# Modulated transformer block: windowed attention, latent attention and mixture of experts

A Trainium2 kernel in Tile, and a series of changes to it. Each change is traced through the code, then its result is given.

The kernel works on eight 128-row latent tiles (0 to 7) and two context tiles (8 and 9). A first loop over `w_mod` forms shift and scale rows; `front` normalises and modulates each tile, `trans` transposes it on TensorE, and `proj` multiplies it by split-precision input weights into PSUM banks of the tags "s", "x" and "m". `evac` then empties those banks into `va`, `ka`, `kr`, `ckv`, `cq` and `qa`, which feed a windowed attention with a sink, a second attention with up-projected keys, and the expert layers. Pools open and close as stacks on the two sides of SBUF. The framework orders reads and writes of each tile by code order and makes a new tile wait for the release of its slot.

## The inputs

The reference program's inputs, by name, type and shape:

~~~text
x: float32 [1, 1024, 1024]
c: float32 [1, 1024]
ctx: float32 [1, 256, 1024]
c_ctx: float32 [1024]
w_mod: float32 [1, 1024, 6144]
b_mod: float32 [1, 6144]
norm_attn: float32 [1, 1024]
norm_ffn: float32 [1, 1024]
w_in: float32 [1, 1024, 1440]
sink: float32 [1, 8]
q_norm: float32 [1, 384]
kv_norm: float32 [1, 256]
w_q_up: float32 [1, 384, 768]
w_kv_up: float32 [1, 256, 1024]
w_out: float32 [1, 1024, 1024]
w_router: float32 [1, 1024, 16]
w_gate: float32 [1, 16, 1024, 512]
w_up: float32 [1, 16, 1024, 512]
w_down: float32 [1, 16, 512, 1024]
norm_final: float32 [1024]
~~~

## The kernel

This version passes the check below. Parts that the changes do not touch are left out, as marked.

~~~python
from contextlib import ExitStack
import numpy as np
import concourse.bass as bass
import concourse.tile as tile
from concourse import mybir
from concourse._compat import with_exitstack
from concourse.masks import make_identity
F32 = mybir.dt.float32
F32R = mybir.dt.float32r
BF = mybir.dt.bfloat16
I32 = mybir.dt.int32
AF = mybir.ActivationFunctionType
OP = mybir.AluOpType
AX = mybir.AxisListType
PSUM = bass.MemoryType.PSUM
DRAM = bass.MemoryType.DRAM
D = 1024
S = 1024
CL = 256
NT = 8
NCT = 2
NK = NT + NCT
WIN = 1440
HA = 8
HB = 8
SC_A = 0.125
SC_B = 96 ** -0.5
NE = 16
CAP = 128
DFF = 512
EPS = 1e-6
NEG = -1e30
def f32(ap):
    return ap.bitcast(F32)
def row(src, off, n, parts):
    return bass.AP(tensor=src.tensor, offset=src.offset + off, ap=[[0, parts], [1, n]])
@with_exitstack
def tile_backbone(ctx: ExitStack, tc, x, c, ctxt, c_ctx, w_mod, b_mod, norm_attn, norm_ffn, w_in,
# ... lines 39 to 47 left out
    class Pool:
        def __init__(self, name, side="left", space=None):
            kw = dict(name=name, bufs=1, side=side, reuse_waits="tile")
            if space is not None:
                kw["space"] = space
            self.g = tc.tile_pool(**kw)
            self.p = self.g.__enter__()
        def tile(self, shape, dt, name, bufs=1, tag=None):
            return self.p.tile(shape, dt, name=name, tag=tag or name, bufs=bufs)
        def close(self):
            self.g.__exit__(None, None, None)
# ... lines 59 to 61 left out
    pe = nc.tensor
    def copy(eng, o, i, scale=None):
        if eng is act:
            if scale is None:
                act.activation(o, i, AF.Copy)
            else:
                act.activation(o, i, AF.Copy, scale=scale)
        else:
            eng.tensor_copy(o, i)
    def split(hi_eng, lo_eng, hi, lo, src):
        copy(hi_eng, hi, src)
        lo_eng.tensor_sub(lo, src, f32(hi))
    dram = Pool("dram", space=DRAM)
    h2d = dram.tile([S, D + NE], F32, "h2d")
    accd = dram.tile([S, D], F32, "accd")
    mixd = [dram.tile([D, 512], F32, f"mixd{i}") for i in range(2)]
    rcd = dram.tile([HA + HB, S], F32, "rcd")
    mrd = dram.tile([1, 2 * D], F32, "mrd")
    modd = dram.tile([4, D], F32, "modd")
    con = Pool("con")
    ident = con.tile([128, 128], F32, "ident")
    make_identity(nc, ident)
    identb = con.tile([128, 128], BF, "identb")
    dve.tensor_copy(identb, ident)
    vc = con.tile([128, 21], F32, "vc")
    cs = con.tile([128, 2, 8], F32, "cs")
    vr = con.tile([21, 128], F32, "vr")
# ... lines 89 to 92 left out
    sinkb = con.tile([128, HA], F32, "sinkb")
    nc.sync.dma_start(out=sinkb, in_=row(sink, 0, HA, 128))
    sink8 = con.tile([128, HA], F32, "sink8")
    ones = con.tile([128, 128], F32, "ones")
    dve.memset(ones, 1.0)
    neghalf = con.tile([128, 1], F32, "neghalf")
    pool.memset(neghalf, -0.5)
    def rstd_of(p, ss, n):
        r = p.tile([128, 1], F32, "rstd", bufs=4)
        pool.tensor_scalar(r, ss, 1.0 / n, EPS, op0=OP.mult, op1=OP.add)
        pool.tensor_tensor(out=r, in0=r, in1=neghalf, op=OP.pow)
        return r
    p1b = Pool("p1b", side="right")
    ckv = p1b.tile([128, NK, 256], F32, "ckv")
    kr = p1b.tile([128, NK, 32], F32, "kr")
    rb = p1b.tile([128, NT, 64], F32, "rb")
    cjunk = p1b.tile([128, 256], F32, "cjunk")
    p1a = Pool("p1a", side="right")
    p1c = Pool("p1c", side="right")
    cq = p1c.tile([128, NT, 384], F32, "cq")
    ra = p1c.tile([128, NT, 128], F32, "ra")
    qa = p1a.tile([128, NT, 512], F32, "qa")
    ka = p1a.tile([128, NK, 128], F32, "ka")
    va = p1a.tile([128, NK, 128], F32, "va")
    mq = p1a.tile([128, 3, 128], F32, "mq")
    mlr = p1b.tile([128, 2, 128], BF, "mlr")
    ph1 = Pool("ph1")
    shb = ph1.tile([128, D], F32, "shb")
    scb = ph1.tile([128, D], F32, "scb")
# ... lines 122 to 124 left out
    def bank(tag, shape=(128, 512)):
        return psa.tile(list(shape), F32, tag, bufs={"s": 3, "x": 2, "m": 3}[tag])
# ... lines 127 to 137 left out
    c4 = con.tile([128, 2, 16], F32R, "c4")
# ... lines 139 to 141 left out
    bsel = con.tile([1, 4], F32, "bsel")
    dve.memset(bsel, 0.0)
    dve.memset(bsel[:, 0:2], 1.0)
    sel = con.tile([4, 2], F32, "sel")
# ... lines 146 to 148 left out
    def load_x(t):
        xt = ph1.tile([128, D], F32, "xt", bufs=3)
        src = xr[t * 128:(t + 1) * 128] if t < NT else cr[(t - NT) * 128:(t - NT + 1) * 128]
        nc.sync.dma_start(out=xt, in_=src)
        xts[t] = xt
    rst = {}
    BIG = 4
    sjunk = ph1b.tile([128, D], BF, "sjunk")
    def stats(t):
        xt = xts[t]
        ss = ph1b.tile([128, 1], F32, "ss", bufs=3)
        act.activation(sjunk, xt, AF.Square, accum_out=ss)
        rst[t] = rstd_of(ph1b, ss, D)
    for n in range(4):
        pe.matmul(psm[n], bsel, brow[:, n * 512:(n + 1) * 512], start=True, stop=False)
    for k in range(8):
        wmh = wmp.tile([128, 2 * D], F32R, "wmh", bufs=2)
        wml = wmp.tile([128, 2 * D], F32R, "wml", bufs=2)
        for q in range(2):
            wm = wmp.tile([128, D], F32, "wm", bufs=6)
            nc.sync.dma_start(out=wm, in_=wmr[k * 128:(k + 1) * 128, q * D:(q + 1) * D])
            sl = slice(q * D, (q + 1) * D)
            split(act, dve, wmh[:, sl], wml[:, sl], wm)
            for w_ in (wmh, wml):
                for n in (2 * q, 2 * q + 1):
                    pe.matmul(psm[n], c4v[:, :, k], w_[:, n * 512:(n + 1) * 512], start=False,
                              stop=(k == 7 and w_ is wml))
    load_x(0)
    nc.sync.dma_start(out=scb, in_=row(norm_attn, 0, D, 128))
    def mod_finish():
        for n in (2, 0, 3, 1):
            copy((act, dve)[n // 2], mr[:, n * 512:(n + 1) * 512], psm[n])
        for n in range(2):
            for o in (D, 0):
                pb = bank("m")
                pe.matmul(pb, sel[:, 0:1].to_broadcast([4, 128]),
                          mr[:, o + n * 512:o + (n + 1) * 512], start=True, stop=True)
                sl = slice(n * 512, (n + 1) * 512)
                if o:
                    dve.scalar_tensor_tensor(scb[:, sl], pb, 1.0, scb[:, sl], op0=OP.add, op1=OP.mult)
                else:
                    act.activation(shb[:, sl], pb, AF.Copy)
            front(0, (n,))
    hT = {}
    def front(t, hs=None):
        if t == NT:
            nc.sync.dma_start(out=scb, in_=mrd[0:1, D:].to_broadcast([128, D]))
            nc.sync.dma_start(out=shb, in_=mrd[0:1, 0:D].to_broadcast([128, D]))
        if t not in rst:
            stats(t)
        xt, r = xts[t], rst[t]
        for sl in (slice(0, D),) if hs is None else [slice(512 * i, 512 * i + 512) for i in hs]:
            dve.scalar_tensor_tensor(xt[:, sl], xt[:, sl], r, scb[:, sl], op0=OP.mult, op1=OP.mult)
            (pool if hs is None else dve).tensor_add(xt[:, sl], xt[:, sl], shb[:, sl])
        hT[t] = xt
    def trans(t):
        h = hT[t]
        hb = ph1b.tile([128, 2, 8, 128], F32R, "hb", bufs=2)
        hh, hl = hb[:, 0], hb[:, 1]
        hT[t] = (h, hh, hl)
        for b in range(2):
            pt = bank("m").rearrange("p (a b) -> p a b", a=4)
            for j in range(4):
                kk = 4 * b + j
                pe.transpose(pt[:, j], h[:, kk * 128:(kk + 1) * 128], ident)
            split(act, dve, hh[:, 4 * b:4 * b + 4], hl[:, 4 * b:4 * b + 4], pt)
    def rope(dst, src, tab, w, nh, eng):
        n = w // 4
        t1 = ph1b.tile([128, 512], F32, "rt1")[:, :nh * w]
        t2 = ph1b.tile([128, 512], F32, "rt2")[:, :nh * w]
        s3 = src
        v = lambda a: a.rearrange("p (h w) -> p h w", w=w)
        dve.tensor_mul(v(t1), s3, tab[:, None, 0:w].to_broadcast([128, nh, w]))
        v5 = lambda a: a.rearrange("p h (a c n) -> p h a c n", a=2, c=2)
        s5 = v5(s3)
        t5 = v5(v(t2))
        sn = tab[:, w:2 * w].rearrange("p (a c n) -> p a c n", a=2, c=2)
        for cc in range(2):
            dve.tensor_mul(t5[:, :, :, cc], s5[:, :, :, 1 - cc],
                           sn[:, None, :, cc].to_broadcast([128, nh, 2, n]))
        eng.tensor_add(dst, v(t1), v(t2))
    def proj(ts, hook=None, lag=0):
        pss = []
        for t in ts:
            lat = t < NT
            groups = [(0, 512), (512, 512), (1024, 416)] if lat else [(512, 256), (1152, 288)]
            pss.append((groups, [bank(g) for g in (("s", "s", "s") if t % 2 == 0 else ("x", "x", "m"))[:len(groups)]]))
        for s in range(8 + lag * (len(ts) - 1)):
            if hook is not None:
                hook(s, pss)
            for j, (t, (groups, ps)) in enumerate(zip(ts, pss)):
                k = s - j * lag
                if not 0 <= k < 8:
                    continue
                h, hh, hl = hT[t]
                for m, (st, mv) in enumerate(((hh, wih), (hh, wil), (hl, wih))):
                    for (o, n), p in zip(groups, ps):
                        pe.matmul(p[:, :n], st[:, k], mv[k][:, o:o + n], start=(k == 0 and m == 0),
                                  stop=(k == 7 and m == 2))
        return [ps for _, ps in pss]
    def evac(t, ps):
        lat = t < NT
        pl = ph1b if lat else p1b
        kt = t + NCT if lat else t - NT
        pk = ps[1] if lat else ps[0]
        pz = ps[2] if lat else ps[1]
        act.activation(va[:, kt], pk[:, 128:256], AF.Copy)
        junk = ph1b.tile([128, 512], F32, "rt1") if lat else cjunk
        ss = pl.tile([128, 4], F32, "ss2", bufs=2)
        o = 128 if lat else 0
        act.activation(junk[:, 0:256], pz[:, o:o + 256], AF.Square, accum_out=ss[:, 0:1])
        rk = rstd_of(pl, ss[:, 0:1], 256)
        if lat:
            act.activation(junk[:, 0:256], pk[:, 256:512], AF.Square, accum_out=ss[:, 1:2])
            act.activation(junk[:, 256:384], pz[:, 0:128], AF.Square, accum_out=ss[:, 2:3])
            pool.tensor_add(ss[:, 3:4], ss[:, 1:2], ss[:, 2:3])
            rq = rstd_of(ph1b, ss[:, 3:4], 384)
            act.activation(cq[:, t, 0:256], pk[:, 256:512], AF.Copy, scale=rq)
            act.activation(cq[:, t, 256:384], pz[:, 0:128], AF.Copy, scale=rq)
        else:
            act.activation(ka[:, kt], pk[:, 0:128], AF.Copy)
            act.activation(kr[:, kt], pz[:, 256:288], AF.Copy)
        if t == NK - 1:
            return lambda: act.activation(ckv[:, kt], pz[:, o:o + 256], AF.Copy, scale=rk)
        act.activation(ckv[:, kt], pz[:, o:o + 256], AF.Copy, scale=rk)
        if lat:
            rope(qa[:, t].rearrange("p (h w) -> p h w", w=64),
                 ps[0].rearrange("p (h w) -> p h w", w=64), ra[:, t], 64, 8, pool)
            rope(ka[:, kt].rearrange("p (h w) -> p h w", w=64),
                 pk[:, 0:128].rearrange("p (h w) -> p h w", w=64), ra[:, t], 64, 2, pool)
            rope(kr[:, kt].rearrange("p (h w) -> p h w", w=32),
                 pz[:, 384:416].rearrange("p (h w) -> p h w", w=32), rb[:, t], 32, 1, dve)
    wih, wil = [], []
    wst_ = {}
    HW = WIN // 2
    def win_load(i):
        k, q = divmod(i, 2)
        wst_[i] = ph1b.tile([128, 768], F32, "wst", bufs=BIG, tag="big")[:, :HW]
        nc.sync.dma_start(out=wst_[i], in_=winr[k * 128:(k + 1) * 128, q * HW:(q + 1) * HW])
    def win_split(k):
        h_ = phw.tile([128, WIN], F32R, f"wih{k}")
        l_ = phw.tile([128, WIN], F32R, f"wil{k}")
        for q in range(2):
            sl = slice(q * HW, (q + 1) * HW)
            split(act, pool if q or not k else dve, h_[:, sl], l_[:, sl], wst_.pop(2 * k + q))
        wih.append(h_)
        wil.append(l_)
    def late_consts():
        pool.memset(mq, 0.0)
        pool.affine_select(out=mq[:, 0], in_=mq[:, 0], pattern=[[1, 128]], compare_op=OP.is_ge, fill=NEG,
                           base=0, channel_multiplier=-1)
        pool.affine_select(out=mq[:, 2], in_=mq[:, 2], pattern=[[-1, 128]], compare_op=OP.is_ge, fill=NEG,
                           base=0, channel_multiplier=1)
        dve.tensor_copy(mlr[:, 0], mq[:, 2])
        dve.tensor_copy(mlr[:, 1], mq[:, 0])
        dve.tensor_scalar(sink8, sinkb, 1.0 / SC_A, None, op0=OP.mult)
    win_load(0)
    win_load(1)
    load_x(1)
    win_load(2)
    win_load(3)
    stats(0)
# ... lines 311 to 314 left out
    trans(0)
    stats(1)
    win_load(4)
    win_load(5)
    win_split(1)
    win_load(6)
    win_load(7)
    LAG = 3
    nrow = cq.rearrange("p t e -> p (t e)")[0:1, 1536:1536 + D]
    def hook(s, pss):
        if 2 <= s < 8:
            win_split(s)
            for i in (2 * s + 4, 2 * s + 5):
                if i < 16:
                    win_load(i)
        if s == 0:
            front(1, (0, 1))
        if s == 2:
            trans(1)
        if s == 4:
            load_x(2)
            nc.sync.dma_start(out=nrow, in_=row(norm_attn, 0, D, 1))
            nc.sync.dma_start(out=ra, in_=rope_a)
            nc.sync.dma_start(out=rb, in_=rope_b)
            load_x(3)
        if s == 7:
            front(2)
        if s == 8:
            evac(0, pss[0][1])
            trans(2)
    ps01 = proj((0, 1), hook, LAG)
    for o in (0, D):
        for n in range(2):
            pb = bank("m", (1, 512))
            pe.matmul(pb, sel[:, 1:2], mr[:, o + n * 512:o + (n + 1) * 512], start=True, stop=True)
            act.activation(mr[0:1, o + n * 512:o + (n + 1) * 512], pb, AF.Copy)
    dve.scalar_tensor_tensor(mr[0:1, D:], mr[0:1, D:], 1.0, nrow, op0=OP.add, op1=OP.mult)
    nc.sync.dma_start(out=mrd, in_=mr[0:1, :])
    front(3)
    late_consts()
    for t in range(2, NK):
        ps = proj((t,), lambda k, pss, t=t: trans(t + 1) if k == 5 and t + 1 < NK else None)[0]
        if t == 2:
            evac(1, ps01[1])
        if t + 2 < NK:
            load_x(t + 2)
            front(t + 2, (0, 1) if t + 2 >= NT else None)
        if t == NK - 3:
            wqf = []
            for k in range(3):
                w = ph1b.tile([128, 768], F32, "wqf", bufs=BIG, tag="big")
                nc.sync.dma_start(out=w, in_=w_q_up.rearrange("l (k p) e -> p (l k) e", p=128)[:, k])
                wqf.append(w)
        last_ckv = evac(t, ps)
    phw.close()
    ph2 = Pool("ph2", side="right")
    wqh = ph2.tile([128, 3, 768], F32R, "wqh")
    wql = ph2.tile([128, 3, 768], F32R, "wql")
    cqh = ph2.tile([128, 3, S], F32R, "cqh")
    cql = ph2.tile([128, 3, S], F32R, "cql")
    for k in range(3):
        split(act, dve, wqh[:, k], wql[:, k], wqf[k])
    ph1b.close()
    ph1.close()
    qbp = Pool("qbp")
    qb = qbp.tile([128, NT, 768], F32, "qb")
    pk = Pool("pk")
    def finish_steps(pl, h, ou, e8):
        st = {}
        hh = h if e8 is not None else HA + h
        def s0():
            l8 = pl.tile([128, 8], F32, "l8", bufs=3)
            nc.scalar.dma_start(out=l8, in_=ou[64:65, :])
            st["l"] = l8
        def s1():
            l8 = st["l"]
            if e8 is not None:
                dve.tensor_add(l8, l8, e8)
            dve.reciprocal(l8, l8)
            nc.sync.dma_start(out=rcd[hh:hh + 1].rearrange("a (p j) -> (a p) j", j=8), in_=l8)
            r = pl.tile([64, S], F32, "rbc", bufs=1)
            nc.sync.dma_start(out=r, in_=rcd[hh:hh + 1].to_broadcast([64, S]))
            st["r"] = r
        def s2():
            for hf in range(2):
                sl = slice(512 * hf, 512 * hf + 512)
                pool.tensor_mul(ou[0:64, sl], ou[0:64, sl], st["r"][:, sl])
                nc.sync.dma_start(out=mixd[hf][hh * 64:(hh + 1) * 64, :], in_=ou[0:64, sl])
        return list(zip((1, 6, 13), (s0, s1, s2)))
    def finish_fast(pl, h, ou, hf):
# ... lines 405 to 407 left out
        def s0():
            pt = bank("m", (128, 4))
            for j in range(4):
                pe.matmul(pt[:, j:j + 1], ou[64:65, o + j * 128:o + (j + 1) * 128], ones[64:65, 0:1],
                          start=True, stop=True)
            st["l"] = pl.tile([128, 4], F32, "lf", bufs=2)
            dve.reciprocal(st["l"], pt)
        def s1():
            pt = bank("m", (64, 512))
            for j in range(4):
                pe.matmul(pt[:, j * 128:(j + 1) * 128], st["l"][:, j:j + 1].to_broadcast([128, 64]), ident,
                          start=True, stop=True)
            dve.tensor_mul(ou[0:64, o:o + 512], ou[0:64, o:o + 512], pt)
            (pool if hf else nc.sync).dma_start(out=mixd[hf][hh * 64:(hh + 1) * 64, :], in_=ou[0:64, o:o + 512])
        return list(zip((2, 3), (s0, s1)))
    class Runner:
        def __init__(self):
            self.at = {}
            self.u = 0
        def add(self, u, f):
            self.at.setdefault(u, []).append(f)
        def run(self, units, emit_s, emit_pv, la):
            n = len(units)
            st = {}
            for u in range(n + la):
# ... lines 433 to 439 left out
                if u >= la:
                    emit_pv(u - la, units[u - la], st.pop(u - la))
            late = [f for u in sorted(self.at) for f in self.at[u]]
            self.at = {}
            return late
    PB = [3, 5]
    def softmax_parts(pl, ps, n, scale):
        pf = pl.tile([128, 512], F32, "pf", bufs=PB[0])
        ph = pl.tile([128, 512], F32R, "ph", bufs=PB[1])
        lo = pl.tile([128, 512], F32R, "pl", bufs=PB[1])
        act.activation(ph[:, :n], ps[:, :n], AF.Exp, scale=scale)
        act.activation(pf[:, :n], ps[:, :n], AF.Exp, scale=scale)
        return pf, ph, lo
    kst = [pk.tile([128, NK * 128], F32R, f"ks{g}") for g in range(2)]
    k1t = [pk.tile([65, NK * 128], F32R, f"k1{g}") for g in range(2)]
    vah = pk.tile([128, NK, 2, 130], F32R, "vah")
    vas = va.rearrange("p t (g d) -> p t g d", g=2)
    def va_prep(t0, t1):
        dve.tensor_copy(vah[:, t0:t1, :, 0:64], vas[:, t0:t1])
        pool.tensor_sub(vah[:, t0:t1, :, 66:130], vas[:, t0:t1], f32(vah[:, t0:t1, :, 0:64]))
    KG = ((2, 6), (6, 10), (0, 2))
    def ka_prep(g, t0, t1):
        n = (t1 - t0) * 128
        pt = bank("m")
        for t in range(t0, t1):
            pe.transpose(pt[:, (t - t0) * 128:(t - t0 + 1) * 128], ka[:, t], ident)
        sl = slice(t0 * 128, t1 * 128)
        pg, other = slice(64 * g, 64 * g + 64), slice(64 - 64 * g, 128 - 64 * g)
        act.activation(kst[g][pg, sl], pt[pg, :n], AF.Copy)
        if g:
            dve.tensor_copy(kst[g][other, sl], f32(kst[g][pg, sl]))
        dve.tensor_sub(kst[g][64:128, sl], pt[pg, :n], f32(kst[g][pg, sl]))
    def k1_prep(g):
        act.activation(k1t[g][0:64, :], f32(kst[g][0:64, :]), AF.Copy)
        act.activation(k1t[g][64:65, :], ones[0:1, 0:1].to_broadcast([1, NK * 128]), AF.Copy)
    QA, E8 = {}, {}
    FK, FB = 2, 4
    B2U = 0
    def prep_a(pair):
        g = pair // 2
        hs = (2 * pair, 2 * pair + 1)
        steps = []
        q2, ql, mx, nm = {}, {}, {}, {}
        def alloc():
            for h in hs:
                q2[h] = pk.tile([128, S], F32R, "q2", bufs=4)
                ql[h] = pk.tile([65, S], F32R, "ql", bufs=4)
                QA[h] = (q2[h], ql[h])
                mx[h] = pk.tile([128, 8, 2], F32, "mx", bufs=4)
            nm["v"] = pk.tile([128, 16], F32, "nm", bufs=2)
        steps.append(alloc)
        pts = {}
        def tr(b):
            pt = pts[b] = bank("m")
            for j in range(4):
                pe.transpose(pt[:, j * 128:(j + 1) * 128],
                             qa[:, 4 * b + j, pair * 128:(pair + 1) * 128], ident)
            act.activation(q2[hs[0]][0:64, b * 512:(b + 1) * 512], pt[0:64], AF.Copy)
        def tr2(b):
            act.activation(q2[hs[1]][64:128, b * 512:(b + 1) * 512], pts[b][64:128], AF.Copy)
        def tr3(b):
            pt = pts.pop(b)
            sl = slice(b * 512, (b + 1) * 512)
            for i, h in enumerate(hs):
                u, v = slice(64 * i, 64 * i + 64), slice(64 - 64 * i, 128 - 64 * i)
                dve.tensor_sub(ql[h][0:64, sl], pt[u], f32(q2[h][u, sl]))
                dve.tensor_copy(q2[h][v, sl], f32(q2[h][u, sl]))
        steps += [lambda: tr(0), lambda: tr2(0), lambda: tr3(0), lambda: tr(1), lambda: tr2(1), lambda: tr3(1), lambda: None]
        def mxc(h, t):
            pm = bank("m").rearrange("p (a b) -> p a b", a=2)
            for j in range(2):
                pe.matmul(pm[:, j], q2[h][0:64, (t + j) * 128:(t + j + 1) * 128], kst[g][0:64, 0:256],
                          start=True, stop=True)
            dve.tensor_reduce(out=mx[h][:, t:t + 2, 0], in_=pm, axis=AX.X, op=OP.max)
        def mxb(h, t):
# ... lines 515 to 519 left out
            junk = pk.tile([128, 384], F32, "mjunk")
# ... lines 521 to 529 left out
        def fin():
            for i, h in enumerate(hs):
                v = nm["v"][:, 8 * i:8 * i + 8]
                dve.tensor_max(v, mx[h][:, :, 0], mx[h][:, :, 1])
                dve.tensor_scalar(v, v, sink8[:, h:h + 1], -1.0, op0=OP.max, op1=OP.mult)
        def fin2():
            pt = bank("m")
            pe.transpose(pt[:16, :128], nm["v"], ident)
            rr = pk.tile([16, 128], F32R, "rr", bufs=2)
            act.activation(rr, pt[:16, :128], AF.Copy)
            for i, h in enumerate(hs):
                pool.dma_start(out=ql[h][64:65, :], in_=rr[8 * i:8 * i + 8, :])
                E8[h] = pk.tile([128, 8], F32, "e8", bufs=6)
                nc.sync.dma_start(out=E8[h], in_=f32(rr[8 * i:8 * i + 8, :]))
        def fin3():
            for h in hs:
                act.activation(E8[h], E8[h], AF.Exp, scale=SC_A, bias=sinkb[:, h:h + 1])
# ... lines 547 to 559 left out
    R = Runner()
    per_pair = len(units) // 4
    def cq_trans(b, k):
        pt = bank("x" if b else "s")
        for j in range(4):
            pe.transpose(pt[:, j * 128:(j + 1) * 128], cq[:, 4 * b + j, k * 128:(k + 1) * 128], ident)
        sl = slice(512 * b, 512 * b + 512)
        act.activation(cqh[:, k, sl], pt, AF.Copy, scale=vc[:, 16 + k:17 + k])
        dve.scalar_tensor_tensor(cql[:, k, sl], pt, vc[:, 16 + k:17 + k], f32(cqh[:, k, sl]),
                                 op0=OP.mult, op1=OP.subtract)
    def q_up(t, g):
        pq = bank("s")
        for k in range(3):
            for m, (st, mv) in enumerate(((cqh, wqh), (cqh, wql), (cql, wqh))):
                pe.matmul(pq[:, :384], st[:, k, t * 128:(t + 1) * 128], mv[:, k, g * 384:(g + 1) * 384],
                          start=(k == 0 and m == 0), stop=(k == 2 and m == 2))
        d3 = qb[:, t, g * 384:(g + 1) * 384].rearrange("p (h w) -> p h w", w=96)
        act.activation(d3, pq[:, :384].rearrange("p (h w) -> p h w", w=96), AF.Copy)
        r3 = d3[:, :, 64:96]
        t1 = ph2.tile([128, 4, 32], F32, "t1", bufs=2)
        t2 = ph2.tile([128, 4, 32], F32, "t2", bufs=2)
        pool.tensor_mul(t1, r3, rb[:, t, None, 0:32].to_broadcast([128, 4, 32]))
        v5 = lambda a: a.rearrange("p h (a c n) -> p h a c n", a=2, c=2)
        sn = rb[:, t, 32:64].rearrange("p (a c n) -> p a c n", a=2, c=2)
        for cc in range(2):
            pool.tensor_mul(v5(t2)[:, :, :, cc], v5(r3)[:, :, :, 1 - cc],
                            sn[:, None, :, cc].to_broadcast([128, 4, 2, 8]))
        pool.tensor_add(r3, t1, t2)
    for k in range(3):
        cq_trans(0, k)
    for t0, t1 in KG:
        ka_prep(0, t0, t1)
    last_ckv()
    sa = prep_a(0)
    fill = [lambda t=t, g=g: q_up(t, g) for t in range(4) for g in range(2)]
    fill = fill[:2] + [x for i in range(3) for x in (lambda k=i: cq_trans(1, k), fill[2 + i])] + fill[5:]
    fill += [lambda t=t, g=g: q_up(t, g) for t in range(4, 8) for g in range(2)]
    fill.insert(8, lambda: dve.tensor_copy(vah[:, :, :, 64], ones[:, 0:2 * NK].rearrange("p (a b) -> p a b", b=2)))
    for i, t in enumerate((0, 5)):
        fill.insert(10 + 3 * i, lambda t=t: va_prep(t, t + 5))
    for i, f in enumerate([lambda: k1_prep(0)] + [lambda t0=t0, t1=t1: ka_prep(1, t0, t1) for t0, t1 in KG] + [lambda: k1_prep(1)]):
        fill.insert(11 + 2 * i, f)
    seq = []
    nf, ns = len(fill) - FK, len(sa)
    for i in range(max(nf, ns)):
        seq += fill[i * nf // ns:(i + 1) * nf // ns] if i < ns else []
        seq += sa[i:i + 1]
    for f in seq + fill[nf:]:
        f()
    ph2.close()
    p1c.close()
    def mod_rest(jj, macc, wtile, u0, du):
        pend = []
        def init():
            for j in range(2):
                pool.memset(macc[j], 0.0)
                nc.sync.dma_start(out=macc[j][0:1], in_=row(b_mod, (2 + jj + j) * D, D, 1))
        def load(k):
            w = wtile()
            nc.sync.dma_start(out=w, in_=wmr[k * 128:(k + 1) * 128, (2 + jj) * D:(4 + jj) * D])
            pend.append((k, w))
        def accum(j):
            k, w = pend[0]
            dve.scalar_tensor_tensor(macc[j], w[:, j], cs[:, 0, k:k + 1], macc[j], op0=OP.mult, op1=OP.add)
            if j == 1:
                pend.pop(0)
        def red(j, n):
            pb = bank("m", (1, 512))
            pe.matmul(pb, ones[:, 0:1], macc[j][:, n * 512:(n + 1) * 512], start=True, stop=True)
            act.activation(macc[j][0:1, n * 512:(n + 1) * 512], pb, AF.Copy)
        R.add(u0, init)
        for k in range(8):
            R.add(u0 + du * k, lambda k=k: load(k))
            for j in range(2):
                R.add(u0 + du * k + (1 + j) * (du // 2) + du // 2, lambda j=j: accum(j))
        for j in range(2):
            for n in range(2):
                R.add(u0 + 9 * du + 2 + 2 * (2 * j + n), lambda j=j, n=n: red(j, n))
            R.add(u0 + 9 * du + 10 + 2 * j, lambda j=j: nc.sync.dma_start(out=modd[jj + j:jj + j + 1, :], in_=macc[j][0:1]))
    pa = Pool("pa")
    mod_rest(0, [pa.tile([128, D], F32, f"macc{j}") for j in range(2)], lambda: pa.tile([128, 2, D], F32, "wm2", bufs=2), 2, 10)
    for pr in range(1, 4):
        steps = prep_a(pr)
        base = (pr - 1) * per_pair
        for i, f in enumerate(steps):
            R.add(max(base - 2, 0) + i * (per_pair - 2) // len(steps), f)
    xo = {}
    OU = {}
    def s_a(u, un):
        h, hf, kc, q0, q1, j, first, last = un
        g = h // 4
        q2, ql = QA[h]
        n = q1 - q0
        ps = bank("s")
        ks = slice(kc * 128, (kc + 1) * 128)
        masks = []
        if j is not None:
            for m, b in ((0, j + 1), (1, j - 1)):
                if q0 <= b * 128 < q1:
                    masks.append((m, b * 128 - q0))
        pe.matmul(ps[:, :n], kst[g][:, ks], q2[:, q0:q1], start=True, stop=False)
        pe.matmul(ps[:, :n], k1t[g][:, ks], ql[:, q0:q1], start=False, stop=not masks)
        for i, (m, o) in enumerate(masks):
            pe.matmul(ps[:, o:o + 128], identb, mlr[:, m], start=False, stop=i == len(masks) - 1)
        pf, ph, lo = softmax_parts(pa, ps, n, SC_A)
        return ph, lo, lambda: (dve if u % 2 else pool).tensor_sub(lo[:, :n], pf[:, :n], f32(ph[:, :n]))
    def pv_a(u, un, pp):
        h, hf, kc, q0, q1, j, first, last = un
# ... lines 668 to 677 left out
        if last:
            if hf == 0:
                OU[h] = pa.tile([65, S], F32, "ou", bufs=2)
# ... lines 681 to 684 left out
    TG = ((0, 4), (4, 8), (8, 10))
    B2 = {}
    def open_b2():
        p1a.close()
        B2["p"] = ph2 = Pool("ph2b", side="right")
        B2["w"] = pa.tile([128, 2, D], F32, "wm2", bufs=2)
        nc.sync.dma_start(out=B2["w"], in_=w_kv_up.rearrange("l (k p) e -> p (l k) e", p=128))
        for n, w in (("cvh", NK * 128), ("cvl", NK * 128), ("wkh", 512), ("wkl", 512), ("wvh", 512), ("wvl", 512)):
            B2[n] = ph2.tile([128, 2, w], F32R, n)
    def ckv_trans(t0, t1, k):
        n = (t1 - t0) * 128
        sl = slice(t0 * 128, t1 * 128)
# ... lines 697 to 702 left out
    def wkv_split(k, a):
        w4 = B2["w"][:, k].rearrange("p (h a d) -> p h a d", a=2, d=64)
        v3 = lambda x: x[:, k].rearrange("p (h d) -> p h d", d=64)
        split(act, pool, v3(B2["wvh" if a else "wkh"]), v3(B2["wvl" if a else "wkl"]), w4[:, :, a])
# ... lines 707 to 717 left out
    kn = pbk.tile([128, 4, NK * 128], F32, "kn")
    vb = pbk.tile([128, NK, 512], F32, "vb")
    khs = [pbk.tile([97, NK * 128], F32R, f"kh{i}") for i in range(2)]
    kls = [pbk.tile([96, NK * 128], F32R, f"kl{i}") for i in range(2)]
    pbq = Pool("pbq")
    def kr_trans(t0, t1):
        n = (t1 - t0) * 128
        sl = slice(t0 * 128, t1 * 128)
        pt = bank("s")
        for t in range(t0, t1):
            pe.transpose(pt[:32, (t - t0) * 128:(t - t0 + 1) * 128], kr[:, t], ident)
        split(act, dve, khs[0][64:96, sl], kls[0][64:96, sl], pt[:32, :n])
    def kr_copy():
        pool.tensor_copy(khs[1][64:96, :], f32(khs[0][64:96, :]))
        pool.tensor_copy(kls[1][64:96, :], f32(kls[0][64:96, :]))
    def kn_mm(pr, t0, t1):
        n = (t1 - t0) * 128
        sl = slice(t0 * 128, t1 * 128)
# ... lines 736 to 741 left out
    def v_mm(t):
        pt = bank("x")
        for k in range(2):
            for m, (st, mv) in enumerate(((cvh, wvh), (cvh, wvl), (cvl, wvh))):
                pe.matmul(pt, st[:, k, t * 128:(t + 1) * 128], mv[:, k], start=(k == 0 and m == 0),
                          stop=(k == 1 and m == 2))
        (act.copy if t % 2 else dve.tensor_copy)(vb[:, t], pt)
# ... lines 749 to 754 left out
    vh = [pbq.tile([128, NK, 130], F32R, f"vh{i}") for i in range(2)]
    for i in range(2):
        dve.tensor_copy(vh[i][:, :, 64], ones[:, 0:NK])
    QB = {}
    def prep_b(h):
# ... lines 760 to 762 left out
        def kprep():
# ... lines 764 to 767 left out
            else:
                scr = pbq.tile([128, NK * 128], F32R, "scr")
# ... lines 770 to 772 left out
        def vprep():
            src = vb[:, :, h * 64:(h + 1) * 64]
            dve.tensor_copy(vv[:, :, 0:64], src)
            pool.tensor_sub(vv[:, :, 66:130], src, f32(vv[:, :, 0:64]))
        def alloc():
            st["q"] = pbq.tile([97, S], F32R, "qh", bufs=2)
            st["l"] = pbq.tile([96, S], F32R, "ql", bufs=2)
            QB[h] = (st["q"], st["l"], kh, kl, vv)
            st["m"] = pbq.tile([128, 8, 3], F32, "mx", bufs=2)
# ... lines 782 to 788 left out
        def mxp(t, j):
            pm = bank("m")
            pe.matmul(pm, st["q"][0:96, t * 128:(t + 1) * 128], kh[0:96, j * 512:(j + 1) * 512],
                      start=True, stop=True)
            dve.tensor_reduce(out=st["m"][:, t, j:j + 1], in_=pm, axis=AX.X, op=OP.max)
        def mxq(t):
            pm = bank("m").rearrange("p (a b) -> p a b", a=2)
            for j in range(2):
                pe.matmul(pm[:, j], st["q"][0:96, (t + j) * 128:(t + j + 1) * 128], kh[0:96, 1024:1280],
                          start=True, stop=True)
            dve.tensor_reduce(out=st["m"][:, t:t + 2, 2], in_=pm, axis=AX.X, op=OP.max)
        def fin():
            nm = pbq.tile([128, 8], F32, "nm", bufs=2)
            dve.tensor_reduce(out=nm, in_=st["m"], axis=AX.X, op=OP.max)
            dve.tensor_scalar(nm, nm, -1.0, None, op0=OP.mult)
            st["nm"] = nm
        def fin2():
# ... lines 806 to 808 left out
            rr = pbq.tile([8, 128], F32R, "rr", bufs=2)
# ... lines 810 to 841 left out
    gab, shf, scf, gfb = (cst.tile([128, D], F32, n) for n in ("gab", "shf", "scf", "gfb"))
# ... lines 843 to 850 left out
    def stage():
        n = slots.pop(0)
        slots.append(n)
        return (wms if n < 4 else wms2 if n < 6 else wms3).tile([128, 2, D], F32, f"wst{n}")
    def load_wo(k):
        w = stage()
        nc.sync.dma_start(out=w, in_=w_out.rearrange("l (k p) e -> p (l k) e", p=128)[:, k:k + 2])
        wof[k], wof[k + 1] = w[:, 0], w[:, 1]
# ... lines 859 to 874 left out
    def pv_b(u, un, pp):
# ... lines 876 to 884 left out
        if last:
            if hf == 0:
                OU[h] = pbt.tile([65, S], F32, "ou", bufs=2)
# ... lines 888 to 905 left out
    affp = mod.tile([128, NT, 32], F32, "aff")
    pool.memset(affp, 0.0)
    aff = affp[:, :, 0:NE]
    srt = [mod.tile([128, 128], F32, f"srt{i}") for i in range(5)]
    thr1 = mod.tile([32, 1], F32, "thr1")
    BIG = 4096.0
    onesb = mod.tile([128, 128], BF, "onesb")
    pool.memset(onesb, 1.0)
    tri = mod.tile([128, 128], BF, "tri")
    pool.affine_select(out=tri, in_=onesb, pattern=[[1, 128]], compare_op=OP.is_gt, fill=0.0, base=0,
                       channel_multiplier=-1)
    slot = mod.tile([128, CAP], F32, "slot")
    pool.iota(slot, pattern=[[1, CAP]], base=0, channel_multiplier=0, allow_small_or_imprecise_dtypes=True)
    pool.tensor_scalar(slot, slot, -BIG, None, op0=OP.add)
    tv = mod.tile([128, NT, 2], BF, "tv")
# ... lines 921 to 925 left out
    MX, MS, OS = {}, {}, {}
    def load_mix(g):
        m = po1.tile([128, 8, 256], F32, "mix", bufs=2)
# ... lines 929 to 934 left out
        for t in (2 * g, 2 * g + 1):
            xt = po.tile([128, D], F32, "xres", bufs=4)
# ... lines 937 to 939 left out
    def msplit(t):
        m = MX[t // 2][0]
        mh = po1.tile([128, 8, 128], F32R, "mixh", bufs=2)
        ml = po1.tile([128, 8, 128], F32R, "mixl", bufs=2)
# ... lines 944 to 947 left out
    def mix7():
        m, _, src = MX[0]
        nc.sync.dma_start(out=m[:, 7:8], in_=src[:, 7:8])
    def msplit7():
        mh, ml, m, sl = MS[0]
        split(act, dve, mh[:, 7:8], ml[:, 7:8], m[:, 7:8, sl])
    wow = []
    def wo_split(k):
        a = po1.tile([128, D], F32R, f"woh{k}")
        b = po1.tile([128, D], F32R, f"wol{k}")
        split(act, dve, a, b, wof[k])
        wow.append((a, b))
# ... lines 960 to 964 left out
    nfb = po.tile([128, D + NE], F32, "h2", bufs=3)[:, :D]
# ... lines 966 to 968 left out
    wrf = po.tile([128, 8, NE], F32, "wrf")
# ... lines 970 to 974 left out
    def omm(t, k0, k1, ns=(0, 1)):
        mh, ml = MS[t][:2]
        if k0 == 0 and ns[0] == 0:
            OS[t] = [pso.tile([128, 512], F32, "o", bufs=4) for _ in range(2)]
# ... lines 979 to 984 left out
    OE = {}
    def oev(t, ns=(0, 1)):
# ... lines 987 to 989 left out
        if ns[0] == 0:
            OE[t] = (po.tile([128, 2], F32, "ss", bufs=2), po.tile([128, D + NE], F32, "h2", bufs=3))
# ... lines 992 to 1008 left out
    TH = {}
    def otr(t, b):
        if b == 0:
            TH[t] = po.tile([128, 8, 128], F32, "th", bufs=2)
        pt = pso.tile([128, 512], F32, "t", bufs=2)
# ... lines 1014 to 1017 left out
    TK = []
# ... lines 1019 to 1021 left out
        def rnd(r):
            o = ls[:, 8 * r:8 * r + 8]
            dve.max(out=o, in_=w)
            if r < CAP // 8 - 1:
                dve.match_replace(out=w, in_to_replace=o, in_values=w, imm_value=-1.0)
        def shift(src, lv):
            if lv == 0:
                dve.tensor_copy(sh[0:32], src[32:64])
                dve.tensor_copy(sh[64:96], src[96:128])
            else:
                dve.tensor_copy(sh[0:32], src[64:96])
        def first(src, n):
            dve.tensor_max(za[:n], src[:n], sh[:n, ::-1])
        def stage_(src, out_, n, d):
            v = lambda x: x[:n].rearrange("p (b c d) -> p b c d", c=2, d=d)
            i, o = v(src), v(out_)
            dve.tensor_max(o[:, :, 0], i[:, :, 0], i[:, :, 1])
            dve.tensor_tensor(out=o[:, :, 1], in0=i[:, :, 0], in1=i[:, :, 1], op=OP.min)
# ... lines 1040 to 1053 left out
    top0 = mod.tile([32, 128], F32, "top0")
    def tk_run(n):
        for _ in range(min(n, len(TK))):
            TK.pop(0)()
    PR = {}
    def rout(t, k0, k1):
        if k0 == 0:
            PR[t] = pso.tile([128, NE], F32, "r", bufs=1)
        for k in range(k0, k1):
            pe.matmul(PR[t], TH[t][:, k], wrf[:, k], start=(k == 0), stop=(k == 7))
    def soft(t):
        h2 = OS.pop(t)
        pr = PR.pop(t)
        lg = po.tile([128, NE], F32, "lg", bufs=2)
        nm = po.tile([128, 2], F32, "nm", bufs=2)
# ... lines 1069 to 1075 left out
    def aft(g):
        pt = pso.tile([128, 128], F32, "q", bufs=1)
        pe.transpose(pt, affp[:, 4 * g:4 * g + 4].rearrange("p a b -> p (a b)"), ident)
        act.activation(srt[0], pt, AF.Copy)
        topk(g)
# ... lines 1081 to 1104 left out
    def w_split(i):
# ... lines 1106 to 1108 left out
        hi = wmoe.tile([128, 2, 512], F32R, "wh", bufs=RING)
        lo = wmoe.tile([128, 2, 512], F32R, "wl", bufs=RING)
# ... lines 1111 to 1113 left out
    LD, LS, RING, NX = 12, 5, 6, 6
# ... lines 1115 to 1166 left out
    pth = psx.tile([128, NE], F32, "t", bufs=2)
    pe.transpose(pth, thr1[:NE, 0:1].to_broadcast([NE, 128]), ident[:NE, :NE])
    ge = pm.tile([128, 2, NT, NE], BF, "ge")
# ... lines 1170 to 1172 left out
    pp = psx.tile([128, 2, NT, NE], F32, "a", bufs=2)
# ... lines 1174 to 1180 left out
    pos = pm.tile([128, 2, NT, NE], F32, "pos")
# ... lines 1182 to 1184 left out
    XG, IDX, XT, VAL, OH = {}, {}, {}, {}, {}
    def onehot(e):
        if e % 2 == 0:
            OH[e // 2] = pm.tile([128, NT, 2, CAP], BF, "oh")
        dve.tensor_tensor(out=OH[e // 2][:, :, e % 2], in0=slot[:, None, :].to_broadcast([128, NT, CAP]),
                          in1=pos[:, 0, :, e:e + 1].to_broadcast([128, NT, CAP]), op=OP.is_equal)
    def pick(e, n):
        o = e % 2
        pi = psx.tile([2, 512], F32, "t", bufs=2)[:, :n * CAP]
# ... lines 1194 to 1196 left out
        i2 = pm.tile([2, 256], F32, "i2")[:, :n * CAP]
        act.activation(i2, pi, AF.Copy)
        return i2
    def pick2(e, n, i2):
        pj = psx.tile([128, 4], F32, "t", bufs=2)
        for j in range(n):
            pe.matmul(pj[:, j:j + 1], i2[:, j * CAP:(j + 1) * CAP], ones[0:2, 0:1], start=True, stop=True)
        ix = pm.tile([128, 2], I32, "ix", bufs=9)
# ... lines 1205 to 1207 left out
    def gather(e):
        xg = pm.tile([128, D + NE], F32, "xg", bufs=2)
        pool.indirect_dma_start(out=xg, out_offset=None, in_=h2d[:, :],
                                in_offset=bass.IndirectOffsetOnAxis(ap=IDX[e], axis=0))
        XG[e] = xg
    def tx(e):
        xg = XG.pop(e)
        th = pm.tile([128, 8, 128], F32R, "xh", bufs=2)
        tl = pm.tile([128, 8, 128], F32R, "xl", bufs=2)
        xk = xg[:, :D].rearrange("s (p k) -> s k p", k=8)
        for b in range(2):
            pt = psx.tile([128, 512], F32, "t", bufs=2)
# ... lines 1220 to 1223 left out
        VAL[e] = pm.tile([128, 1], F32, "val", bufs=3)
# ... lines 1225 to 1227 left out
    def gu_step(i, e, k):
        th, tl = XT[e]
        if k == 0:
            acc[e] = (psx.tile([128, 512], F32, "a", bufs=2), psx.tile([128, 512], F32, "u", bufs=2))
# ... lines 1232 to 1244 left out
    def h_trans(e):
        hh = GU.pop(e).rearrange("s (p k) -> s k p", k=4)
        pt = psx.tile([128, 512], F32, "t", bufs=2)
        for j in range(4):
            pe.transpose(pt[:, j * 128:(j + 1) * 128], hh[:, j], ident)
        if e < NE - 1:
            th = pm.tile([128, 4, 128], F32R, "hth", bufs=1)
            tl = pm.tile([128, 4, 128], F32R, "htl", bufs=1)
        else:
            xl = pm.tile([128, 8, 128], F32R, "xl", bufs=2)
# ... lines 1255 to 1257 left out
    LATE = (NE - 2, NE - 1)
    def pair(au):
        return [psx.tile([128, 512], F32, tg, bufs=2 if au else 1) for tg in ("au" if au else ("y0", "y1"))]
    def late(t, j):
        if j == 0:
            PF[t] = pair(t % 3)
        for n in range(2):
            for m in range(2):
                pe.matmul(PF[t][n], OT[LATE[j]][:, t], Y[LATE[j]][m][:, n], start=(j == 0 and m == 0),
                          stop=(j == 1 and m == 1))
    PF = {}
    def d_step(i, e, k):
# ... lines 1270 to 1277 left out
        if k == 3:
# ... lines 1279 to 1285 left out
            if e in LATE:
                yh = wmoe.tile([128, 2, 512], F32R, "wh", bufs=RING)
                yl = wmoe.tile([128, 2, 512], F32R, "wl", bufs=RING)
# ... lines 1289 to 1298 left out
    OT = {}
    def oh_trans(e, b):
        if b == 0:
            OT[e] = pm.tile([128, 8, 128], F32R, "xh", bufs=2)
        ot = OT[e]
        if True:
            pt = psx.tile([128, 512], F32, "t", bufs=2)
# ... lines 1306 to 1364 left out
    FS = {}
# ... lines 1366 to 1379 left out
    for t in range(NT):
# ... lines 1381 to 1385 left out
        ss = pm.tile([128, 2], F32, "fss", bufs=4)
# ... lines 1387 to 1417 left out
_INS = ["x", "c", "ctx", "c_ctx", "w_mod", "b_mod", "norm_attn", "norm_ffn", "w_in", "sink", "q_norm",
        "kv_norm", "w_q_up", "w_kv_up", "w_out", "w_router", "w_gate", "w_up", "w_down", "norm_final"]
def kernel(**inputs):
# ... lines 1421 to 1424 left out
    def add(name, a):
        a = np.ascontiguousarray(a)
        arrays[f"in_{name}_dram"] = a
        args.append(nc.dram_tensor(f"in_{name}_dram", a.shape, mybir.dt.from_np(a.dtype),
                                   kind="ExternalInput").ap())
# ... lines 1430 to 1433 left out
    args.append(nc.dram_tensor("out_0_dram", (1, S, D), F32, kind="ExternalOutput").ap())
# ... lines 1435 to 1439 left out
~~~

## The check

Each version is built for the chip and then run in the instruction-level simulator with its race detector on. The run must end, and the outputs must be finite and agree with the reference within bounds. A version can fail by a data race (a PSUM bank conflict among them), a semaphore race, a deadlock, NaN or inf, wrong values, a read of memory that it has not written, or a refusal by the build. The simulator fills memory that was never written with NaN and refuses most reads of bytes that still belong to an earlier tile. Tile gives a tile its slot at its first write; tiles of one tag take their slots in the order in which the code first writes them, while other ready work may be reordered; a deadlock over slots is found when the kernel is built.

## Change 1, to the kernel above

~~~diff
--- before.py
+++ after.py
@@ -173,13 +173,16 @@
                 for n in (2 * q, 2 * q + 1):
                     pe.matmul(psm[n], c4v[:, :, k], w_[:, n * 512:(n + 1) * 512], start=False,
                               stop=(k == 7 and w_ is wml))
-    load_x(0)
+        if k in (3, 5):
+            load_x((k - 3) // 2)
+        if k == 7:
+            stats(0)
     nc.sync.dma_start(out=scb, in_=row(norm_attn, 0, D, 128))
     def mod_finish():
-        for n in (2, 0, 3, 1):
-            copy((act, dve)[n // 2], mr[:, n * 512:(n + 1) * 512], psm[n])
-        for n in range(2):
-            for o in (D, 0):
+        for n in (2, 3, 0, 1):
+            copy((act, dve)[n % 2], mr[:, n * 512:(n + 1) * 512], psm[n])
+        for o in (D, 0):
+            for n in range(2):
                 pb = bank("m")
                 pe.matmul(pb, sel[:, 0:1].to_broadcast([4, 128]),
                           mr[:, o + n * 512:o + (n + 1) * 512], start=True, stop=True)
@@ -188,18 +191,18 @@
                     dve.scalar_tensor_tensor(scb[:, sl], pb, 1.0, scb[:, sl], op0=OP.add, op1=OP.mult)
                 else:
                     act.activation(shb[:, sl], pb, AF.Copy)
-            front(0, (n,))
     hT = {}
-    def front(t, hs=None):
+    def front(t, fast=False):
         if t == NT:
             nc.sync.dma_start(out=scb, in_=mrd[0:1, D:].to_broadcast([128, D]))
             nc.sync.dma_start(out=shb, in_=mrd[0:1, 0:D].to_broadcast([128, D]))
         if t not in rst:
             stats(t)
-        xt, r = xts[t], rst[t]
-        for sl in (slice(0, D),) if hs is None else [slice(512 * i, 512 * i + 512) for i in hs]:
+        xt = xts.pop(t)
+        r = rst.pop(t)
+        for sl in (slice(0, 512), slice(512, D)) if fast else (slice(0, D),):
             dve.scalar_tensor_tensor(xt[:, sl], xt[:, sl], r, scb[:, sl], op0=OP.mult, op1=OP.mult)
-            (pool if hs is None else dve).tensor_add(xt[:, sl], xt[:, sl], shb[:, sl])
+            (dve if fast else pool).tensor_add(xt[:, sl], xt[:, sl], shb[:, sl])
         hT[t] = xt
     def trans(t):
         h = hT[t]
@@ -268,8 +271,6 @@
         else:
             act.activation(ka[:, kt], pk[:, 0:128], AF.Copy)
             act.activation(kr[:, kt], pz[:, 256:288], AF.Copy)
-        if t == NK - 1:
-            return lambda: act.activation(ckv[:, kt], pz[:, o:o + 256], AF.Copy, scale=rk)
         act.activation(ckv[:, kt], pz[:, o:o + 256], AF.Copy, scale=rk)
         if lat:
             rope(qa[:, t].rearrange("p (h w) -> p h w", w=64),
@@ -302,18 +303,15 @@
         dve.tensor_copy(mlr[:, 0], mq[:, 2])
         dve.tensor_copy(mlr[:, 1], mq[:, 0])
         dve.tensor_scalar(sink8, sinkb, 1.0 / SC_A, None, op0=OP.mult)
-    win_load(0)
-    win_load(1)
-    load_x(1)
-    win_load(2)
-    win_load(3)
-    stats(0)
+    for i in range(4):
+        win_load(i)
+    stats(1)
     mod_finish()
     wmp.close()
     phw = Pool("phw", side="right")
     win_split(0)
+    front(0, True)
     trans(0)
-    stats(1)
     win_load(4)
     win_load(5)
     win_split(1)
@@ -328,7 +326,7 @@
                 if i < 16:
                     win_load(i)
         if s == 0:
-            front(1, (0, 1))
+            front(1, True)
         if s == 2:
             trans(1)
         if s == 4:
@@ -358,14 +356,15 @@
             evac(1, ps01[1])
         if t + 2 < NK:
             load_x(t + 2)
-            front(t + 2, (0, 1) if t + 2 >= NT else None)
+            front(t + 2, t + 2 >= NT)
         if t == NK - 3:
             wqf = []
             for k in range(3):
                 w = ph1b.tile([128, 768], F32, "wqf", bufs=BIG, tag="big")
                 nc.sync.dma_start(out=w, in_=w_q_up.rearrange("l (k p) e -> p (l k) e", p=128)[:, k])
                 wqf.append(w)
-        last_ckv = evac(t, ps)
+        if t < NK - 1:
+            evac(t, ps)
     phw.close()
     ph2 = Pool("ph2", side="right")
     wqh = ph2.tile([128, 3, 768], F32R, "wqh")
@@ -457,21 +456,19 @@
     def va_prep(t0, t1):
         dve.tensor_copy(vah[:, t0:t1, :, 0:64], vas[:, t0:t1])
         pool.tensor_sub(vah[:, t0:t1, :, 66:130], vas[:, t0:t1], f32(vah[:, t0:t1, :, 0:64]))
-    KG = ((2, 6), (6, 10), (0, 2))
-    def ka_prep(g, t0, t1):
+    def ka_prep(t0, t1):
         n = (t1 - t0) * 128
         pt = bank("m")
         for t in range(t0, t1):
             pe.transpose(pt[:, (t - t0) * 128:(t - t0 + 1) * 128], ka[:, t], ident)
         sl = slice(t0 * 128, t1 * 128)
-        pg, other = slice(64 * g, 64 * g + 64), slice(64 - 64 * g, 128 - 64 * g)
-        act.activation(kst[g][pg, sl], pt[pg, :n], AF.Copy)
-        if g:
-            dve.tensor_copy(kst[g][other, sl], f32(kst[g][pg, sl]))
-        dve.tensor_sub(kst[g][64:128, sl], pt[pg, :n], f32(kst[g][pg, sl]))
-    def k1_prep(g):
-        act.activation(k1t[g][0:64, :], f32(kst[g][0:64, :]), AF.Copy)
-        act.activation(k1t[g][64:65, :], ones[0:1, 0:1].to_broadcast([1, NK * 128]), AF.Copy)
+        act.activation(kst[0][0:64, sl], pt[0:64, :n], AF.Copy)
+        dve.tensor_sub(kst[0][64:128, sl], pt[0:64, :n], f32(kst[0][0:64, sl]))
+        act.activation(kst[1][64:128, sl], pt[64:128, :n], AF.Copy)
+        dve.tensor_copy(kst[1][0:64, sl], f32(kst[1][64:128, sl]))
+        dve.tensor_sub(kst[1][64:128, sl], pt[64:128, :n], f32(kst[1][64:128, sl]))
+        for g in range(2):
+            act.activation(k1t[g][0:64, sl], pt[64 * g:64 * g + 64, :n], AF.Copy)
     QA, E8 = {}, {}
     FK, FB = 2, 4
     B2U = 0
@@ -587,9 +584,11 @@
         pool.tensor_add(r3, t1, t2)
     for k in range(3):
         cq_trans(0, k)
-    for t0, t1 in KG:
-        ka_prep(0, t0, t1)
-    last_ckv()
+    ka_prep(2, 6)
+    ka_prep(6, 10)
+    evac(NK - 1, ps)
+    for g in range(2):
+        act.activation(k1t[g][64:65, :], ones[0:1, 0:1].to_broadcast([1, NK * 128]), AF.Copy)
     sa = prep_a(0)
     fill = [lambda t=t, g=g: q_up(t, g) for t in range(4) for g in range(2)]
     fill = fill[:2] + [x for i in range(3) for x in (lambda k=i: cq_trans(1, k), fill[2 + i])] + fill[5:]
@@ -597,8 +596,7 @@
     fill.insert(8, lambda: dve.tensor_copy(vah[:, :, :, 64], ones[:, 0:2 * NK].rearrange("p (a b) -> p a b", b=2)))
     for i, t in enumerate((0, 5)):
         fill.insert(10 + 3 * i, lambda t=t: va_prep(t, t + 5))
-    for i, f in enumerate([lambda: k1_prep(0)] + [lambda t0=t0, t1=t1: ka_prep(1, t0, t1) for t0, t1 in KG] + [lambda: k1_prep(1)]):
-        fill.insert(11 + 2 * i, f)
+    fill.insert(1, lambda: ka_prep(0, 2))
     seq = []
     nf, ns = len(fill) - FK, len(sa)
     for i in range(max(nf, ns)):
~~~

This change moves early `x` loads and statistics into the `w_mod` loop, builds `scb` before `shb`, merges the key preparation into `ka_prep`, and delays `evac(NK - 1, ps)`. Two things are to be checked: whether everything the delayed `evac` reads is still held after `ph1b` and `ph1` close, and whether `ka_prep(0, 2)` writes its part of `kst` and `k1t` before any reader.

With `t` equal to 9, `lat` is false, so `pl = ph1b if lat else p1b` picks `p1b`: `ss2` and `rk` come from there, `junk` is `cjunk`, and `rope` with its `ph1b` scratch is not called. The results go to `va`, `ka`, `kr` and `ckv`, in `p1a` and `p1b`, which stay open. The sources are tile 9's two "x" banks. Ahead of the call, `cq_trans(0, k)` takes "s" and the two `ka_prep` calls take "m"; `cq_trans(1, k)` wants "x" only inside `fill`, behind it. All its operands are still held.

`ka_prep(0, 2)` transposes `ka[:, 0]` and `ka[:, 1]`, written by `evac(8)` and the delayed call, both earlier in the code. It is `fill[1]` of 23 entries, `nf` is 21, and chunk `i` precedes `sa[i]`. The first eight steps of `sa` fill only `q2` and `ql`; `mxc`, the reader of key columns 0:256, comes later. `fill[1]` precedes `sa[8]` for any `sa` of up to 94 steps, and two heads of eight query tiles stay far below that. `k1t` is read in `s_a`, after all of `seq`.

Verdict: it passes the check.

Result: the version passed the check.

## Change 2, to the kernel above

~~~diff
--- before.py
+++ after.py
@@ -227,12 +227,13 @@
             dve.tensor_mul(t5[:, :, :, cc], s5[:, :, :, 1 - cc],
                            sn[:, None, :, cc].to_broadcast([128, nh, 2, n]))
         eng.tensor_add(dst, v(t1), v(t2))
+    ORDER = (0, 1, 2, 3, 4, 5, 6, 8, 9, 7)
     def proj(ts, hook=None, lag=0):
         pss = []
         for t in ts:
             lat = t < NT
             groups = [(0, 512), (512, 512), (1024, 416)] if lat else [(512, 256), (1152, 288)]
-            pss.append((groups, [bank(g) for g in (("s", "s", "s") if t % 2 == 0 else ("x", "x", "m"))[:len(groups)]]))
+            pss.append((groups, [bank(g) for g in (("s", "s", "s") if ORDER.index(t) % 2 == 0 else ("x", "x", "m"))[:len(groups)]]))
         for s in range(8 + lag * (len(ts) - 1)):
             if hook is not None:
                 hook(s, pss)
~~~

This change picks the PSUM tags in `proj` by a tile's position in `ORDER`, while the main loop still runs in numeric order. Two things are to be checked: whether tile 8 can take its two "x" banks after `evac(7, ps)`, and whether the three `cq_trans(0, k)` calls can get "s" banks while `last_ckv` has yet to read `pz`.

`ORDER.index` gives 9 for tile 7, 7 for tile 8 and 8 for tile 9, so their tags are "x", "x", "m", then "x", "x", then "s", "s". Tiles 0 to 6 keep their parity. Iteration 7 traces `evac(7, ps)` before tile 8's `proj` begins. Its copies, squares and three `rope` calls read all three banks, and none needs anything of tile 8. Both "x" slots are thus freed by earlier work, and tile 8's first matmuls merely wait. `trans(9)`, inside that `proj`, takes "m", which has three slots.

The three "s" slots were last used by tile 6 and emptied by `evac(6, ps)`. Tile 9 takes two. `evac(9, ps)` finishes with `ps[0]` through the `va` and `ka` copies and leaves only `ps[1]`, its `pz`, to the returned lambda. Two slots remain for the `cq_trans(0, k)` calls, and each call empties its bank with an `act` copy and a `dve` subtraction, so the third call reuses a slot without needing `last_ckv`. `ka_prep` uses "m". `last_ckv()` then reads `pz` with `rk` from `p1b` and frees the third slot.

Verdict: it passes the check.

Result: the version passed the check.

## Change 3, on top of change 1

~~~diff
--- before.py
+++ after.py
@@ -346,7 +346,7 @@
             pb = bank("m", (1, 512))
             pe.matmul(pb, sel[:, 1:2], mr[:, o + n * 512:o + (n + 1) * 512], start=True, stop=True)
             act.activation(mr[0:1, o + n * 512:o + (n + 1) * 512], pb, AF.Copy)
-    dve.scalar_tensor_tensor(mr[0:1, D:], mr[0:1, D:], 1.0, nrow, op0=OP.add, op1=OP.mult)
+    dve.scalar_tensor_tensor(mr[0:1, D:], mr[0:1, D:], 1.0, brow[:, 0:D], op0=OP.add, op1=OP.mult)
     nc.sync.dma_start(out=mrd, in_=mr[0:1, :])
     front(3)
     late_consts()
~~~

This change makes the `scalar_tensor_tensor` that forms the context scale row read `brow[:, 0:D]` instead of `nrow`. Two things are to be checked: whether `brow[:, 0:D]` holds the `norm_attn` row when that instruction reads it, and whether `brow` still owns its bytes at that point.

The bias matmuls `pe.matmul(psm[n], bsel, brow[:, n * 512:(n + 1) * 512], start=True, stop=False)` open the four modulation sums with `brow`. Columns 0 to 1023 enter `psm[0]` and `psm[1]`, the half that `mod_finish` takes at offset 0 and copies into `shb`. So `brow[:, 0:D]`, as those matmuls read it, is the bias of the shift. The `norm_attn` row is still loaded into `nrow` at `s == 4`, which the changed instruction no longer reads. It forms (1 + scale) times `brow[:, 0:D]`, where (1 + scale) times `norm_attn` is needed.

The instruction is traced after `wmp.close()` and after `phw` has opened. Ownership does not rescue it: `brow` was never loaded with the `norm_attn` row.

The product goes through `mr[0:1, D:]` and `mrd` into `scb` when `front` meets `t == NT`, on all 128 partitions. Context tiles 8 and 9 are modulated with it, so their `ka`, `va`, `kr` and `ckv` rows are wrong. The latent queries attend to those keys and values, and the output leaves the reference.

Verdict: it gives wrong values.

Result: the version gave wrong values.

~~~text
output 0 (1, 1024, 1024): relative error 1.240e+00 (under 2e-2 is asked for); farthest at (0, 472, 340): 31.55318260192871 for -12.17436695098877
~~~

## Change 4, to the kernel above

~~~diff
--- before.py
+++ after.py
@@ -457,7 +457,7 @@
     def va_prep(t0, t1):
         dve.tensor_copy(vah[:, t0:t1, :, 0:64], vas[:, t0:t1])
         pool.tensor_sub(vah[:, t0:t1, :, 66:130], vas[:, t0:t1], f32(vah[:, t0:t1, :, 0:64]))
-    KG = ((2, 6), (6, 10), (0, 2))
+    KG = ((0, 2), (2, 6), (6, 10))
     def ka_prep(g, t0, t1):
         n = (t1 - t0) * 128
         pt = bank("m")
~~~

This change reorders `KG` so that `ka_prep` handles key tiles 0 to 1 first, for both groups. Two things are to be checked: whether `ka[:, 0:2]` is written by the evacuations of tiles 8 and 9 before `ka_prep(g, 0, 2)` transposes it, and whether all three ranges of `kst` are written before `k1_prep` and the score matmuls read them.

For context tiles `evac` sets `kt = t + NCT if lat else t - NT`, so tile 8 fills `ka[:, 0]` and tile 9 fills `ka[:, 1]`, each by `act.activation(ka[:, kt], pk[:, 0:128], AF.Copy)`. That line stands ahead of the early return at `t == NK - 1`; the deferred lambda holds only the `ckv` copy. Both calls are made in the projection loop, before the first `ka_prep(0, 0, 2)`, so its transposes wait for the ACT writes whichever range leads. Tile 9's banks are tagged "x", and the "m" bank of each `ka_prep` is emptied within the call.

The ranges cover columns 0:256, 256:768 and 768:1280, disjoint and together `NK * 128`. Group 0 is finished before `sa = prep_a(0)`, hence before `mxc` and `k1_prep(0)`. `k1_prep(0)`, the three `ka_prep(1, ...)` calls and `k1_prep(1)` enter `fill` at 11, 13, 15, 17 and 19; each later insert has a higher index, so three `ka_prep(1, ...)` calls still precede `k1_prep(1)`. All of `seq + fill[nf:]` runs before the steps of pairs 2 and 3 and before `s_a`, the readers of group 1. Every column is written ahead of its readers.

Verdict: it passes the check.

Result: the version passed the check.
